# A change to a kernel

A Trainium2 kernel in Tile. Each change is traced through the code before it is run; then its result is given, and at the end why.

## The reference

~~~python
import jax, jax.numpy as jnp
from jax import lax
import numpy as np
D_MODEL = 2048
BATCH = 1
SEQ = 256
DEPTH = 2
GRID_W = 64
HEAD_DIM = 128
NA_HEADS = D_MODEL // HEAD_DIM
NA_WIN_ROWS = 8
NA_WIN_COLS = 16
DIL_GROUPS = ((128, 1), (512, 4), (2048, 16))
DIL_HEADS = 8
ROPE_THETA = 500000.0
ROPE_DIM = HEAD_DIM // 4
D_FF = 4 * D_MODEL
N_MIXERS = 2
BLOCK_Q = 128
EPS = 1e-6
NEG = -1e30
kernel_name = "hybrid_natten_dilated_encoder"
def rms_norm(x, g):
    xf = x.astype(jnp.float32)
    y = xf * lax.rsqrt(jnp.mean(xf * xf, axis=-1, keepdims=True) + EPS)
    return (y * g.astype(jnp.float32)).astype(x.dtype)
def sq_relu_mlp(h, w1, w2):
    return jnp.square(jax.nn.relu(h @ w1)) @ w2
def neighbourhood_attention(h, w_qkv, rpb, w_o):
    B, T, _ = h.shape
    rows = T // GRID_W
    kh = min(NA_WIN_ROWS, rows)
    kw = NA_WIN_COLS
    qkv = (h @ w_qkv).reshape(B, rows, GRID_W, 3, NA_HEADS, HEAD_DIM)
    q = qkv[:, :, :, 0] * (HEAD_DIM ** -0.5)
    k = qkv[:, :, :, 1]
    v = qkv[:, :, :, 2]
    cols = np.arange(GRID_W)
    col_start = np.clip(cols - kw // 2, 0, GRID_W - kw)
    col_mask = (cols[None, :] >= col_start[:, None]) & (cols[None, :] < col_start[:, None] + kw)
    col_idx = np.clip(cols[None, :] - cols[:, None] + NA_WIN_COLS - 1, 0, 2 * NA_WIN_COLS - 2)
    rpb_cols = rpb[:, :, col_idx].transpose(0, 2, 1, 3)
    mask = jnp.asarray(col_mask)[:, None, :]
    def one_row(r):
        rs = jnp.clip(r - kh // 2, 0, rows - kh)
        q_r = lax.dynamic_index_in_dim(q, r, axis=1, keepdims=False)
        k_r = lax.dynamic_slice_in_dim(k, rs, kh, axis=1)
        v_r = lax.dynamic_slice_in_dim(v, rs, kh, axis=1)
        row_off = rs + jnp.arange(kh) - r
        bias = jnp.take(rpb_cols, row_off + NA_WIN_ROWS - 1, axis=2)
        s = jnp.einsum('bqhd,brwhd->bhqrw', q_r, k_r).astype(jnp.float32)
        s = s + bias.astype(jnp.float32)[None]
        s = jnp.where(mask, s, NEG)
        p = jax.nn.softmax(s, axis=(-2, -1))
        return jnp.einsum('bhqrw,brwhd->bqhd', p.astype(v.dtype), v_r)
    out = lax.map(one_row, jnp.arange(rows))
    out = out.transpose(1, 0, 2, 3, 4).reshape(B, T, NA_HEADS * HEAD_DIM)
    return out @ w_o
def apply_partial_rotary(x, cos, sin):
    half = ROPE_DIM // 2
    x1 = x[..., :half]
    x2 = x[..., half:ROPE_DIM]
    return jnp.concatenate([x1 * cos - x2 * sin, x2 * cos + x1 * sin, x[..., ROPE_DIM:]], axis=-1)
def banded_attention(q, k, v, half):
    L, hd = q.shape[-2], q.shape[-1]
    lead = q.shape[:-2]
    nl = len(lead)
    qb = min(BLOCK_Q, L)
    nb = -(-L // qb)
    pad = nb * qb - L
    qp = jnp.pad(q, [(0, 0)] * nl + [(0, pad), (0, 0)]).reshape(*lead, nb, qb, hd)
    kp = jnp.pad(k, [(0, 0)] * nl + [(half, half + pad), (0, 0)])
    vp = jnp.pad(v, [(0, 0)] * nl + [(half, half + pad), (0, 0)])
    idx = np.arange(nb)[:, None] * qb + np.arange(qb + 2 * half)[None, :]
    kb = jnp.take(kp, idx, axis=-2)
    vb = jnp.take(vp, idx, axis=-2)
    qpos = np.arange(nb)[:, None] * qb + np.arange(qb)[None, :]
    kpos = idx - half
    valid = ((np.abs(kpos[:, None, :] - qpos[:, :, None]) <= half)
             & (kpos[:, None, :] >= 0) & (kpos[:, None, :] < L))
    s = jnp.einsum('...nqd,...nkd->...nqk', qp, kb).astype(jnp.float32)
    s = jnp.where(jnp.asarray(valid), s, NEG)
    lse = jax.nn.logsumexp(s, axis=-1)
    p = jnp.exp(s - lse[..., None])
    o = jnp.einsum('...nqk,...nkd->...nqd', p.astype(v.dtype), vb)
    o = o.reshape(*lead, nb * qb, hd)[..., :L, :]
    lse = lse.reshape(*lead, nb * qb)[..., :L]
    return o, lse
def dilated_attention(h, w_qkv, w_o):
    B, T, _ = h.shape
    G = len(DIL_GROUPS)
    qkv = (h @ w_qkv).reshape(B, T, G, 3, DIL_HEADS, HEAD_DIM)
    pos = jnp.arange(T, dtype=jnp.float32)
    inv_freq = ROPE_THETA ** (-jnp.arange(0, ROPE_DIM, 2, dtype=jnp.float32) / ROPE_DIM)
    ang = pos[:, None] * inv_freq[None, :]
    cos = jnp.cos(ang)[:, None, :].astype(h.dtype)
    sin = jnp.sin(ang)[:, None, :].astype(h.dtype)
    outs, lses = [], []
    for g, (window, dil) in enumerate(DIL_GROUPS):
        L = T // dil
        n_side = (window // 2) // dil
        def split(t):
            return t.reshape(B, L, dil, DIL_HEADS, HEAD_DIM).transpose(0, 3, 2, 1, 4)
        q = apply_partial_rotary(qkv[:, :, g, 0], cos, sin) * (HEAD_DIM ** -0.5)
        k = apply_partial_rotary(qkv[:, :, g, 1], cos, sin)
        v = qkv[:, :, g, 2]
        o, lse = banded_attention(split(q), split(k), split(v), n_side)
        outs.append(o.transpose(0, 3, 2, 1, 4).reshape(B, T, DIL_HEADS, HEAD_DIM))
        lses.append(lse.transpose(0, 3, 2, 1).reshape(B, T, DIL_HEADS))
    wts = jax.nn.softmax(jnp.stack(lses, axis=0), axis=0)
    o = jnp.einsum('gbth,gbthd->bthd', wts.astype(h.dtype), jnp.stack(outs, axis=0))
    return o.reshape(B, T, DIL_HEADS * HEAD_DIM) @ w_o
def setup_inputs(seed: int = 0) -> dict:
    key = jax.random.key(seed)
    ks = jax.random.split(key, 16)
    f32 = jnp.float32
    G = len(DIL_GROUPS)
    def w(k, shape, fan_in):
        return jax.random.normal(k, shape, f32) * (fan_in ** -0.5)
    def gain(k):
        return 1.0 + 0.02 * jax.random.normal(k, (D_MODEL,), f32)
    return {
        "x": jax.random.normal(ks[0], (BATCH, SEQ, D_MODEL), f32),
        "na_norm": gain(ks[1]),
        "na_wqkv": w(ks[2], (D_MODEL, 3 * NA_HEADS * HEAD_DIM), D_MODEL),
        "na_rpb": 0.1 * jax.random.normal(ks[3], (NA_HEADS, 2 * NA_WIN_ROWS - 1, 2 * NA_WIN_COLS - 1), f32),
        "na_wo": w(ks[4], (NA_HEADS * HEAD_DIM, D_MODEL), NA_HEADS * HEAD_DIM),
        "ffn0_norm": gain(ks[5]),
        "ffn0_w1": w(ks[6], (D_MODEL, D_FF), D_MODEL),
        "ffn0_w2": w(ks[7], (D_FF, D_MODEL), D_FF),
        "dil_norm": gain(ks[8]),
        "dil_wqkv": w(ks[9], (D_MODEL, G * 3 * DIL_HEADS * HEAD_DIM), D_MODEL),
        "dil_wo": w(ks[10], (DIL_HEADS * HEAD_DIM, D_MODEL), DIL_HEADS * HEAD_DIM),
        "ffn1_norm": gain(ks[11]),
        "ffn1_w1": w(ks[12], (D_MODEL, D_FF), D_MODEL),
        "ffn1_w2": w(ks[13], (D_FF, D_MODEL), D_FF),
        "final_norm": gain(ks[14]),
    }
def reference(x, na_norm, na_wqkv, na_rpb, na_wo, ffn0_norm, ffn0_w1, ffn0_w2,
              dil_norm, dil_wqkv, dil_wo, ffn1_norm, ffn1_w1, ffn1_w2, final_norm):
    mixer_norms = (na_norm, dil_norm)
    ffns = ((ffn0_norm, ffn0_w1, ffn0_w2), (ffn1_norm, ffn1_w1, ffn1_w2))
    for i in range(DEPTH):
        m = i % N_MIXERS
        hn = rms_norm(x, mixer_norms[m])
        if m == 0:
            x = x + neighbourhood_attention(hn, na_wqkv, na_rpb, na_wo)
        else:
            x = x + dilated_attention(hn, dil_wqkv, dil_wo)
        g, w1, w2 = ffns[i]
        x = x + sq_relu_mlp(rms_norm(x, g), w1, w2)
    return rms_norm(x, final_norm)
_drawn_inputs = setup_inputs
def setup_inputs(seed=0):
    import zlib
    import numpy as np
    out = dict(_drawn_inputs(seed))
    spreads = {}
    factors = {'na_norm': 7.214,
     'na_rpb': 2.717,
     'ffn0_norm': 2.935,
     'dil_norm': 8.0,
     'ffn1_norm': 12.824,
     'final_norm': 7.816}
    for name, (base, spread) in spreads.items():
        noise = np.random.default_rng([zlib.crc32(name.encode()), seed]).standard_normal(out[name].shape)
        drawn = base * np.exp(spread * noise) if base else spread * noise
        out[name] = __import__('jax').numpy.asarray(drawn.astype(out[name].dtype))
    for name, factor in factors.items():
        out[name] = (out[name] * factor).astype(out[name].dtype)
    return out
~~~

## The kernel

This version passes the check below. Parts that the changes do not touch are left out, as marked.

~~~python
from contextlib import ExitStack
import concourse.bass as bass
import concourse.tile as tile
from concourse import mybir
from concourse.masks import make_identity
from concourse._compat import with_exitstack
F32 = mybir.dt.float32
F32R = mybir.dt.float32r
AF = mybir.ActivationFunctionType
ALU = mybir.AluOpType
AX = mybir.AxisListType
P = 128
T = 256
D = 2048
KT = D // P
# ... lines 16 to 19 left out
SCALE = HD ** -0.5
GRID_W = 64
# ... lines 22 to 24 left out
    def __init__(self, kind, loads, quarters):
        self.kind = kind
        self.loads = loads
        self.quarters = quarters
        self.evac = []
        self.after = [[] for _ in range(4)]
        self.tasks = [[] for _ in range(4)]
        self.post = []
        self.hi, self.lo = [None] * 7, [None] * 7
@with_exitstack
def tile_encoder(ctx: ExitStack, tc: tile.TileContext, ins, out):
    nc = tc.nc
    const = ctx.enter_context(tc.tile_pool(name="const", bufs=1))
    xpool = ctx.enter_context(tc.tile_pool(name="xpool", bufs=4))
    opool = ctx.enter_context(tc.tile_pool(name="opool", bufs=4))
    wpool = ctx.enter_context(tc.tile_pool(name="wpool", bufs=3))
    hlpool = ctx.enter_context(tc.tile_pool(name="hlpool", bufs=4))
    small = ctx.enter_context(tc.tile_pool(name="small", bufs=4))
    psum = ctx.enter_context(tc.tile_pool(name="psum", bufs=1, space=bass.MemoryType.PSUM))
# ... lines 44 to 46 left out
    ident = const.tile([P, P], F32, name="ident")
# ... lines 48 to 51 left out
    gT = const.tile([P, 4, KT], F32, name="gT")
    namask = const.tile([P, GRID_W], F32, name="namask")
    banks = psum.tile([P, 8, 512], F32, name="banks")
    class Part:
        pool = guard = None
        def begin(self, name):
            self.end()
            self.name = name
            self.guard = tc.tile_pool(name=name, bufs=1, reuse_waits="tile")
            self.pool = self.guard.__enter__()
        def end(self):
            if self.guard is not None:
# ... lines 64 to 74 stand in the diff
        def acc(self):
            self.pair, self.order = (self.pair + 1) % 3, None
            return banks[:, 2 * self.pair:2 * self.pair + 2, :]
        def misc(self):
            if steps[now["i"]].kind == "a":
# ... lines 80 to 84 left out
    now = {"i": 0}
    ps = Banks()
    x_in = ins["x"].rearrange("(t p) d -> p t d", p=P)
    steps = []
    def load(i):
        if i >= len(steps):
            return
        s = steps[i]
        s.w = wpool.tile([P, 4, 512], F32, name="w", tag="w")
        if i:
            for src, lo, hi in s.loads:
                nc.sync.dma_start(s.w[:, lo:hi, :], src)
    def load_half(i, u):
        nc.sync.dma_start(steps[i].w[:, 2 * u:2 * u + 2, :], steps[i].loads[0][0][:, 2 * u:2 * u + 2, :])
    def subtract(engine, out, a, b):
        engine.tensor_tensor(out=out, in0=a, in1=b, op=ALU.subtract)
    def add(engine, out, a, b):
        engine.tensor_tensor(out=out, in0=a, in1=b, op=ALU.add)
    def two_parts(s, u):
        hi = hlpool.tile([P, 2, 512], F32R, name="wh", tag="wh")
        lo = hlpool.tile([P, 2, 512], F32R, name="wl", tag="wl")
        for a in range(2):
            s.hi[2 * u + a], s.lo[2 * u + a] = hi[:, a, :], lo[:, a, :]
        return hi, lo
# ... lines 109 to 114 left out
        elif n in (1, 3):
# ... lines 116 to 125 left out
    def prep_x(s, n):
        w = s.w
        if n == 0:
            t = s.sums = part.pool.tile([P, 3, 512], F32, name="sums", tag="sums", bufs=1)
# ... lines 130 to 142 left out
        else:
            hi, lo = two_parts(s, 0)
# ... lines 145 to 147 left out
    def split(dst_hi, dst_lo, src):
        nc.scalar.copy(dst_hi, src)
        nc.vector.tensor_tensor(out=dst_lo, in0=src, in1=dst_hi.bitcast(F32), op=ALU.subtract)
    def three(o, left, right, start, stop):
        nc.tensor.matmul(o, left[0], right[0], start=start, stop=False)
        nc.tensor.matmul(o, left[0], right[1], start=False, stop=False)
        nc.tensor.matmul(o, left[1], right[0], start=False, stop=stop)
    def gemm_cols(w, col, xT, nk, done):
        acc = {}
# ... lines 157 to 181 stand in the diff
        for j in range(2):
            def ev(j=j):
                b = part.pool.tile([P, 2, T], F32, name="b", tag="b", bufs=2)
                nc.scalar.copy(b, acc[j][:, :, T:])
# ... lines 186 to 192 stand in the diff
        xh, xl = xt[:, a, 0, ts_], xt[:, a, 1, ts_]
        three(o, (xh, xl), (s.hi[a], s.lo[a]), start, stop)
    def gemm_rows(w, col, xT, ks, acc, first_k, last_k):
        made = []
        for k in ks:
            def quarter(s, a, k=k):
                if k == first_k and a == 0:
                    pair = ps.acc()
                    for tb in range(2):
                        acc[tb] = pair[:, tb, :]
                for tb in range(2):
                    products(acc[tb], s, xT[k], a, slice(tb * P, (tb + 1) * P),
                             k == first_k and a == 0, k == last_k and a == 3)
            s = Step("a", [(block(w, k, col), 0, 4)], quarter)
            steps.append(s)
            made.append(s)
        return made
    def sum_banks():
        if ps.order is None:
            l = ps.pair
# ... lines 213 to 219 stand in the diff
    STD = {(0, 0): "2", (0, 1): "3", (1, 0): "4", (1, 1): "S"}
    def gemm_pair(w, cp, A, sums_of, order, finish, split_end=False):
        made, q = [], {}
        first_x = [n for n, o in enumerate(order) if o[0] == "x"]
# ... lines 224 to 232 stand in the diff
            if not q:
                q.update({k: banks[:, n, :] for k, n in sum_banks().items()})
            three(q[bank], a, b, bank not in touched, last)
            touched.add(bank)
        X = (("1", "A11", 2), ("2", "A12", 3), ("6", "S2", 6), ("7", "S3", 4), ("4", "A22", 0), ("3", "S4", 1),
             ("5", "S1", 5))
        for n, (kind, pair) in enumerate(order):
            k, u = pair // 2, pair % 2
            loads = [(w[k, 2 * cp + c].rearrange("p (a n) -> p a n", n=512)[:, 2 * u:2 * u + 2, :],
                      2 - 2 * c, 4 - 2 * c) for c in (1, 0)]
            if kind == "x":
                def quarter(s, m, pair=pair, n=n):
                    for bank, a, b in X[2 * m:2 * m + 2]:
                        product(bank, left(pair, a), (s.hi[b], s.lo[b]), n == first_x[-1] and bank in "1567")
            else:
                def quarter(s, m, pair=pair, n=n):
# ... lines 249 to 257 left out
        if split_end:
            ends = made[-2:]
            for e, s in enumerate(ends):
                def quarter(s, m, e=e):
                    tb, m = m // 2, m % 2
                    pair = order[len(order) - 2 + m][1]
                    for kk in range(2):
                        b = 2 * (1 - e) + kk
# ... lines 266 to 271 stand in the diff
                nc.scalar.copy(C[:, 0, :], q["1"])
                subtract(nc.vector, C[:, 1, :], q["6"], C[:, 0, :])
            elif m == 1:
# ... lines 275 to 283 stand in the diff
        C, own = q["C"][:, 2 * tb + c, :], q[STD[tb, c]]
        if (tb, c) == (1, 0):
            subtract(nc.vector, out, own, C)
# ... lines 287 to 294 stand in the diff
        def squares(self, c):
            for tb in range(2):
                junk = scratch([P, 512], "junk")
                nc.scalar.activation(junk, x[:, tb, c * 512:(c + 1) * 512], AF.Square,
                                     accum_out=self.ss[:, tb, c:c + 1])
        def transposes(self, c, half):
            self.tp = ps.misc()
            for a in range(2):
                kt = 4 * c + 2 * half + a
# ... lines 304 to 310 stand in the diff
                raw = scratch([P, 2, T], "gx")
# ... lines 312 to 318 stand in the diff
                src = self.tp[:, a % 2, :]
                hi, lo = xT[:, a, 0, :], xT[:, a, 1, :]
                if self.perm:
                    src = src.rearrange("p (j s r) -> p r s j", s=4, r=4)
                    hi = hi.rearrange("p (r s j) -> p r s j", s=4, r=4)
                    lo = lo.rearrange("p (r s j) -> p r s j", s=4, r=4)
                g = gT[:, self.n, 4 * c + a:4 * c + a + 1]
                if which == "hi":
# ... lines 327 to 336 left out
        def rstd(self):
# ... lines 338 to 341 left out
        def rows(self):
# ... lines 343 to 346 left out
        def rows_out(self):
            self.bc = small.tile([P, T], F32, name="rbc", tag="rbc", bufs=1)
            src, dst = self.bc_ps[:, 0, :], self.bc
            if self.perm:
                src = src.rearrange("p (j s r) -> p r s j", s=4, r=4)
                dst = dst.rearrange("p (r s j) -> p r s j", s=4, r=4)
            nc.vector.tensor_copy(dst, src)
        def cols(self):
            self.r_ps = ps.misc()
            for tb in range(2):
                nc.tensor.matmul(self.r_ps[:, 0, 2 * tb:2 * tb + 2], self.bc[:, tb * P:(tb + 1) * P],
                                 ident[:, 0:2], start=True, stop=True)
        def cols_out(self):
# ... lines 360 to 370 stand in the diff
        nc.scalar.copy(sums[:, 0], c)
        subtract(nc.vector, lo, raw, hi.bitcast(F32))
        subtract(nc.vector, sums[:, 1], c, sums[:, 0].bitcast(F32))
    def rsqrt_mean(ss):
        a = small.tile([P, 2], F32, name="ms", tag="ms", bufs=2)
        nc.vector.tensor_reduce(out=a, in_=ss, op=ALU.add, axis=AX.X)
        nc.vector.tensor_scalar(out=a, in0=a, scalar1=1.0 / D, scalar2=EPS, op0=ALU.mult, op1=ALU.add)
        r = small.tile([P, 2], F32, name="rstd", tag="rstd", bufs=2)
# ... lines 379 to 386 left out
    def add_rows(made, col_block, acc, norm, chunk_done):
        cs = slice(col_block * 512, (col_block + 1) * 512)
        for tb in range(2):
# ... lines 390 to 401 left out
    def at(i, pe=None, post=None, quarter=1):
        later.append((i, pe, post, quarter))
# ... lines 404 to 406 left out
    def pending_norm(get, bc):
        def chunk_done(step, c, delay=0, late=0):
            i = steps.index(step)
            for half in range(2):
                at(i + 1 + delay, lambda half=half: get().transposes(c, half), lambda half=half: get().parts(c, half),
                   quarter=1 + half + late)
            if c == NB - 1:
                at(i, None, lambda: get().rstd())
                if bc:
                    at(i + 2, lambda: get().rows(), lambda: get().rows_out())
# ... lines 417 to 425 stand in the diff
        lo = part.pool.tile([P, 2, 512], F32R, name="v", tag="mid", bufs=9)
        for tb in range(2):
            nc.scalar.activation(hi[:, tb, :], acc[tb], AF.Copy, scale=r[:, tb:tb + 1])
        for tb in range(2):
            nc.vector.scalar_tensor_tensor(out=lo[:, tb, :], in0=acc[tb], scalar=r[:, tb:tb + 1],
                                           in1=hi[:, tb, :].bitcast(F32), op0=ALU.mult, op1=ALU.subtract)
        return hi, lo
    class NaHeads:
        def __init__(self, c):
# ... lines 435 to 442 stand in the diff
                                          [[1, GRID_W], [31, 6], [1, GRID_W]]))
        def mask_bias(self):
            v = self.bias.rearrange("p h o c -> p (h o) c")
            nc.vector.tensor_tensor(out=v, in0=v, in1=namask.unsqueeze(1).to_broadcast([P, 24, GRID_W]),
                                    op=ALU.add)
        def qk(self, which):
            t = [part.pool.tile([P, 4, T], F32R, name="qk", tag="mid", bufs=9) for _ in range(2)]
            setattr(self, which, t)
            scale = SCALE if which == "q" else 1.0
            def done(zs):
                for z in zs:
                    nc.vector.scalar_tensor_tensor(
                        out=z, in0=z, scalar=scale, in1=n0.bc.unsqueeze(1).to_broadcast([P, 2, T]),
                        op0=ALU.mult, op1=ALU.mult)
# ... lines 457 to 464 stand in the diff
            for tb in range(2):
# ... lines 466 to 472 stand in the diff
                                        in1=self.bias[:, h, 2 - 2 * tb:6 - 2 * tb, ::-1], op=ALU.add)
            softmax(p)
            setattr(self, f"p{h}", p)
        def s2_pe(self, h):
            pt = ps.misc()
            self.pt = pt
            p = getattr(self, f"p{h}")
            for kt in range(2):
# ... lines 481 to 487 stand in the diff
            o = ps.misc()
# ... lines 489 to 500 stand in the diff
        nc.vector.tensor_reduce(out=m, in_=p, op=ALU.max, axis=AX.X, negate=True)
        z = small.tile([P, 2], F32, name="sum", tag="sum")
        for tb in range(2):
            nc.scalar.activation(p[:, tb, :], p[:, tb, :], AF.Exp, bias=m[:, tb:tb + 1],
                                 accum_out=z[:, tb:tb + 1])
        nc.vector.reciprocal(z, z)
# ... lines 507 to 532 stand in the diff
            made = gemm_rows(w, c * 512, xT, [k], accs[c], 0, nk - 1)
            if k == nk - 1:
                add_rows(made, c, accs[c], norm, chunk_done)
    def begin_norm(n, perm, pairs=()):
# ... lines 537 to 546 stand in the diff
            last = g == 3
            pairs2 = (3, 5) if last else (2, 3, 5)
            hT, sums = [None] * 4, {}
            def hidden(made, q, cp, hT=hT, sums=sums, pairs2=pairs2, last=last):
                i = steps.index(made[-1]) + 1
                def squared_relu(tb, n):
                    c = q["C"][:, 2 * tb + n, :]
                    nc.scalar.activation(c, c, AF.Relu, scale=norm.r[:, tb:tb + 1])
# ... lines 555 to 558 left out
                for r in range(4):
# ... lines 560 to 567 left out
                    def post(r=r, held=held):
# ... lines 569 to 588 left out
                def put(tb, c):
                    add(nc.vector, to(cp, tb, c), to(cp, tb, c), q[STD[tb, c]])
# ... lines 591 to 636 left out
    parts[len(steps)] = "attention"
# ... lines 638 to 648 left out
        for which, scale in (("q", SCALE), ("k", 1.0)):
# ... lines 650 to 656 left out
    class DilHeads:
        def __init__(self, hh):
            self.hh = hh
            self.q, self.k, self.v, self.sc = {}, {}, {}, {}
        def qk(self, which, g):
            dt = F32R if g == 0 else F32
            t = [part.pool.tile([P, 4, T], dt, name="qk", tag="mid", bufs=9) for _ in range(2 if g == 0 else 1)]
            getattr(self, which)[g] = t
# ... lines 665 to 671 stand in the diff
                nc.vector.tensor_tensor(out=o[:32], in0=o[:32], in1=sh, op=ALU.add)
            def parts(j, z):
                if g == 0:
                    split(t[0][:, 2 * j:2 * j + 2, :], t[1][:, 2 * j:2 * j + 2, :], z)
            def done(zs):
                late.append(lambda: turn(0, zs[0]))
                late.append(lambda: [turn(1, zs[1]), parts(0, zs[0])])
                late.append(lambda: parts(1, zs[1]))
            return done
        def v_out(self, g, acc):
            if g == 0:
                self.v[g] = split_v(acc, n2.r)
                return
            t = part.pool.tile([P, 2, 512], F32, name="v", tag="mid", bufs=9)
            self.v[g] = t
            for tb in range(2):
                nc.scalar.activation(t[:, tb, :], acc[tb], AF.Copy, scale=n2.r[:, tb:tb + 1])
# ... lines 689 to 709 left out
        def s2_pe(self, h):
            p = self.sc[h // 2][:, h % 2]
            self.pt = [ps.misc() for _ in range(2)]
            for tb in range(2):
                blk = slice(tb * P, (tb + 1) * P)
                for kt in range(2):
                    nc.tensor.transpose(self.pt[0][:, kt, blk], p[:, tb, kt * P:(kt + 1) * P], ident)
                for g in (1, 2):
                    nc.tensor.transpose(self.pt[1][:, g - 1, blk], p[:, tb, (g + 1) * P:(g + 2) * P], ident)
# ... lines 719 to 725 stand in the diff
        def s3_pe(self, h):
            o = ps.misc()
            self.o = o
            hi, lo, pT = getattr(self, f"pT{h}")
            hs = slice(h * P, (h + 1) * P)
            for kt in range(2):
                three(o[:, 0, :], [v[:, kt, hs] for v in self.v[0]], [hi[:, kt, :], lo[:, kt, :]], kt == 0, False)
# ... lines 733 to 737 left out
        def s3_post(self, h):
            if dil_oT[self.hh] is None:
                dil_oT[self.hh] = opool.tile([P, 4, 2, T], F32R, name="oT", tag="o")
            t = dil_oT[self.hh]
            src = self.o[:, 0, :].rearrange("p (r s j) -> p j s r", r=4, s=4)
            hi = t[:, h, 0, :].rearrange("p (j s r) -> p j s r", r=4, s=4)
            lo = t[:, h, 1, :].rearrange("p (j s r) -> p j s r", r=4, s=4)
# ... lines 745 to 750 left out
        H = DilHeads(hh)
        H.done = {}
# ... lines 753 to 773 left out
    class Final:
        perm = False
        def __init__(self):
            self.ss = small.tile([P, 2, NB], F32, name="ss", tag="ss", bufs=2)
            self.part = small.tile([P, 2], F32, name="part", tag="part", bufs=1)
            self.o_v = out.rearrange("(t p) d -> p t d", p=P)
        def load(self):
            self.g = xpool.tile([P, D], F32, name="gf", tag="xT")
            nc.scalar.dma_start(self.g, ins["final_norm"].to_broadcast([P, D]))
# ... lines 783 to 791 left out
        def squares(self, c):
            for tb in range(2):
                self.square(c, tb)
                self.times_gain(c, tb)
            if c == NB - 2:
                nc.vector.tensor_reduce(out=self.part, in_=self.ss[:, :, :NB - 1], op=ALU.add, axis=AX.X)
                nc.vector.tensor_scalar(out=self.part, in0=self.part, scalar1=1.0 / D, scalar2=EPS,
                                        op0=ALU.mult, op1=ALU.add)
        def finish(self, tb, put):
# ... lines 801 to 811 left out
            for c in range(NB):
                cs = slice(c * 512, (c + 1) * 512)
# ... lines 814 to 826 left out
    for i, pe, post, q in later:
        if pe is None:
            steps[i].post.append(post)
        else:
            steps[i].tasks[q].append((pe, post))
    for i, n, f in later_after:
        steps[i].after[n].append(f)
    def load_x(begin, end):
# ... lines 835 to 862 stand in the diff
            part.begin(parts[i])
        if i == 1:
            load(4)
        for n in range(4):
            s.quarters(s, n)
            for pe, post in s.tasks[n]:
                pe()
            for f in s.after[n]:
# ... lines 871 to 877 stand in the diff
                prep(i + 2, n)
            for pe, post in s.tasks[n]:
                post()
            if n == 1:
                run_late()
        for f in s.evac:
# ... lines 884 to 907 left out
    for tb in range(2):
# ... lines 909 to 939 left out
    ins = {
        name: nc.dram_tensor(f"in_{name}_dram", a.shape, mybir.dt.from_np(a.dtype), kind="ExternalInput").ap()
        for name, a in data.items()
    }
# ... lines 944 to 948 left out
~~~

## The check

Each version is built for the chip and then run in the instruction-level simulator with its race detector on. The run must end, and the outputs must be finite and agree with the reference within bounds. A version can fail by a data race, a semaphore race, a deadlock, NaN or inf, wrong values, a read of memory that it has not written, or a refusal by the build. The simulator fills memory that was never written with NaN and refuses most reads of bytes that still belong to an earlier tile. Tile gives a tile its slot at its first write; tiles of one tag take their slots in the order in which the code first writes them, while other ready work may be reordered; a deadlock over slots is found when the kernel is built.

## Change 1, to the kernel above

~~~diff
--- before.py
+++ after.py
@@ -64,11 +64,11 @@
                 self.guard.__exit__(None, None, None)
                 self.guard = None
     part = Part()
-    part.begin("attention")
+    part.begin("first")
     def scratch(shape, name):
         if part.name[0] == "f":
             return part.pool.tile(shape, F32, name=name, tag="t", bufs=2)
-        return part.pool.tile(shape, F32, name=name, tag="p", bufs=5)
+        return part.pool.tile(shape, F32, name=name, tag="p", bufs=6)
     class Banks:
         pair, single = 2, 1
         spare, order = [], None
@@ -157,25 +157,25 @@
         made = []
         for k in range(nk):
             def quarter(s, n, k=k):
-                if k == 0:
-                    if s is steps[0]:
-                        n = (0, 2, 1, 3)[n]
-                    if n % 2 == 0:
-                        acc[n // 2] = ps.acc()
-                    js, parts = range(n // 2 * 2, n // 2 * 2 + 2), range(n % 2 * 2, n % 2 * 2 + 2)
-                elif steps.index(s) < 3:
-                    js, parts = range(4), (n,)
+                if k == 0 and n < 2:
+                    acc[n] = ps.acc()
+                if k == nk - 1:
+                    js, high, low = (n // 2 * 2, n // 2 * 2 + 1), ((0, 1, 2, 3), ())[n % 2], ((), (0, 1, 2, 3))[n % 2]
+                elif k == 0:
+                    js = (n % 2 * 2, n % 2 * 2 + 1)
+                    high, low = ((range(4), ()), ((), range(4)))[n // 2]
                 else:
-                    js, parts = (n,), range(4)
-                for j in js:
-                    o = acc[j // 2][:, j % 2, :]
-                    cs = slice(j * P, (j + 1) * P)
-                    for a in parts:
-                        nc.tensor.matmul(o, s.hi[a][:, cs], xT[k][:, a].rearrange("p h t -> p (h t)"),
+                    two = (n % 2 * 2, n % 2 * 2 + 1)
+                    js, high, low = range(4), (two, ())[n // 2], ((), two)[n // 2]
+                for a in high:
+                    for j in js:
+                        nc.tensor.matmul(acc[j // 2][:, j % 2, :], s.hi[a][:, j * P:(j + 1) * P],
+                                         xT[k][:, a].rearrange("p h t -> p (h t)"),
                                          start=k == 0 and a == 0, stop=False)
-                    for a in parts:
-                        nc.tensor.matmul(o[:, :T], s.lo[a][:, cs], xT[k][:, a, 0, :],
-                                         start=False, stop=k == nk - 1 and a == 3)
+                for a in low:
+                    for j in js:
+                        nc.tensor.matmul(acc[j // 2][:, j % 2, :T], s.lo[a][:, j * P:(j + 1) * P],
+                                         xT[k][:, a, 0, :], start=False, stop=k == nk - 1 and a == 3)
             s = Step("a", [(block(w, k, col), 0, 4)], quarter)
             steps.append(s)
             made.append(s)
@@ -186,7 +186,7 @@
                 z = part.pool.tile([P, 2, T], F32, name="z", tag="z", bufs=2)
                 nc.vector.tensor_tensor(out=z, in0=acc[j][:, :, :T], in1=b, op=ALU.add)
                 acc[("z", j)] = z
-            made[-1].evac.append(ev)
+            (made[-1].evac if j else made[-1].after[1]).append(ev)
         made[-1].post.append(lambda: done([acc[("z", j)] for j in range(2)]))
         return made
     def products(o, s, xt, a, ts_, start, stop):
@@ -213,7 +213,7 @@
             a, b = (l + 1) % 3, (l + 2) % 3
             ps.order = [2 * a, 2 * a + 1, 2 * b, 2 * b + 1, 6, 7, 2 * l, 2 * l + 1]
         order, ps.order = ps.order, ps.order[4:] + ps.order[:4]
-        ps.spare = order[4:]
+        ps.spare = order[4:] * (2 if now["i"] == 0 else 1)
         ps.taken = {q: order[n] for n, q in enumerate(("2", "4", "S", "3", "1", "6", "7", "5"))}
         return ps.taken
     QUARTERS = (0, 0), (1, 0), (1, 1), (0, 1)
@@ -224,9 +224,10 @@
         touched = set()
         def left(pair, which):
             t, u = A[pair // 2], 2 * (pair % 2)
-            if which in ("S2", "S3", "S4"):
+            names = ("S3", "S2", "S4", "S1")[:sums_of[pair].shape[2]] if pair in sums_of else ()
+            if which in names:
                 c = sums_of[pair]
-                return [c[:, h, ("S3", "S2", "S4").index(which), :] for h in range(2)]
+                return [c[:, h, names.index(which), :] for h in range(2)]
             a, ts_ = {"A11": (0, 0), "A12": (1, 0), "S1": (0, 1), "A21": (0, 1), "A22": (1, 1)}[which]
             return [t[:, u + a, h, ts_ * P:(ts_ + 1) * P] for h in range(2)]
         def product(bank, a, b, last):
@@ -266,6 +267,14 @@
                         a = (("A11", "A12"), ("A21", "A22"))[tb][kk]
                         product(STD[tb, e], left(pair, a), (ends[m].hi[b], ends[m].lo[b]), m == 1 and kk == 1)
                 s.quarters = quarter
+        if made[0] is steps[0]:
+            def arriving(s, m):
+                kk, c = m % 2, m // 2
+                for tb in range(2):
+                    a = (("A11", "A12"), ("A21", "A22"))[tb][kk]
+                    b = 2 * (1 - c) + kk
+                    product(STD[tb, c], left(order[0][1], a), (s.hi[b], s.lo[b]), False)
+            made[0].quarters = arriving
         def begin(m):
             if m == 0:
                 C = q["C"] = part.pool.tile([P, 4, 512], F32, name="C", tag="C")
@@ -275,9 +284,10 @@
                 subtract(nc.vector, q["C"][:, 2, :], q["C"][:, 1, :], q["7"])
             elif m == 2:
                 add(nc.vector, q["C"][:, 1::2, :], q["C"][:, 1:3, :], q["5"].unsqueeze(1).to_broadcast([P, 2, 512]))
-        s = made[first_x[-1] + 1]
-        for m in range(3):
-            s.after[0 if s is made[-1] else m].append(lambda m=m: begin(m))
+        if first_x:
+            s = made[first_x[-1] + 1]
+            for m in range(3):
+                s.after[0 if s is made[-1] else m].append(lambda m=m: begin(m))
         finish(made, q)
         return made
     def last_sum(q, tb, c, out):
@@ -287,8 +297,8 @@
         else:
             add(nc.vector, out, C, own)
     class Norm:
-        def __init__(self, n, perm, pairs=()):
-            self.n, self.perm = n, perm
+        def __init__(self, n, perm, pairs=(), keep=False):
+            self.n, self.perm, self.keep = n, perm, keep
             self.pairs, self.sums = pairs, {}
             self.xT = [None] * NB
             self.ss = small.tile([P, 2, NB], F32, name="ss", tag="ss", bufs=2)
@@ -304,7 +314,7 @@
                 for tb in range(2):
                     nc.tensor.transpose(self.tp[:, a, tb * P:(tb + 1) * P], x[:, tb, kt * P:(kt + 1) * P], ident)
         def parts(self, c, half):
-            if half == 0:
+            if self.xT[c] is None:
                 self.xT[c] = xpool.tile([P, 4, 2, T], F32R, name="xT", tag="xT")
             xT = self.xT[c]
             if 2 * c + half in self.pairs:
@@ -312,7 +322,8 @@
                 for a in range(2):
                     k = 4 * c + 2 * half + a
                     nc.scalar.activation(raw[:, a, :], self.tp[:, a, :], AF.Copy, scale=gT[:, self.n, k:k + 1])
-                self.sums[2 * c + half] = part.pool.tile([P, 2, 3, P], F32R, name="xs", tag="xs", bufs=len(self.pairs))
+                self.sums[2 * c + half] = part.pool.tile([P, 2, 3 + self.keep, P], F32R, name="xs", tag="xs",
+                                                              bufs=len(self.pairs))
                 sums_and_parts(raw, xT, half, self.sums[2 * c + half])
                 return
             for which, a in [(which, 2 * half + a) for which in ("hi", "lo") for a in range(2)]:
@@ -360,11 +371,12 @@
             self.r = small.tile([P, 2], F32, name="rstd", tag="rstd", bufs=2)
             nc.vector.tensor_copy(self.r, self.r_ps[:, 0, 0:4].rearrange("p (t u) -> p t u", u=2)[:, :, 0])
     def sums_and_parts(raw, t, half, sums):
-        c = scratch([P, 3, P], "c")
+        c = scratch([P, sums.shape[2], P], "c")
         a11, a21, a12, a22 = raw[:, 0, :P], raw[:, 0, P:], raw[:, 1, :P], raw[:, 1, P:]
+        s1 = c[:, 3, :] if sums.shape[2] == 4 else a21
         subtract(nc.vector, c[:, 0, :], a11, a21)
-        subtract(nc.vector, a21, a21, a22)
-        subtract(nc.vector, c[:, 1, :], a11, a21)
+        subtract(nc.vector, s1, a21, a22)
+        subtract(nc.vector, c[:, 1, :], a11, s1)
         subtract(nc.vector, c[:, 2, :], a12, c[:, 1, :])
         hi, lo = (t[:, 2 * half:2 * half + 2, h, :] for h in range(2))
         nc.scalar.copy(hi, raw)
@@ -417,9 +429,10 @@
                 if get().perm:
                     at(i + 3, lambda: get().cols(), lambda: get().cols_out())
         return chunk_done
-    norms = [Norm(0, False), None, None, None]
+    V_PAIRS = (3, 5, 6, 7)
+    norms = [Norm(0, False, V_PAIRS, True), None, None, None]
     n0 = norms[0]
-    na_oT = [None] * 4
+    vo = [None] * 4
     rpb = ins["rpb"]
     def split_v(acc, r):
         hi = part.pool.tile([P, 2, 512], F32R, name="v", tag="mid", bufs=9)
@@ -435,8 +448,7 @@
             self.c = c
         def load_bias(self, h):
             if h == 0:
-                pool, tag = ((opool, "o"), (part.pool, "bias"))[self.c % 2]
-                self.bias = pool.tile([P, 4, 6, GRID_W], F32, name="bias", tag=tag)
+                self.bias = part.pool.tile([P, 4, 6, GRID_W], F32, name="bias", tag="bias", bufs=2)
             for e in range(2):
                 nc.sync.dma_start(self.bias[e * GRID_W:(e + 1) * GRID_W, h],
                                   bass.AP(rpb.tensor, (self.c * 4 + h) * RPB + (5 - e) * 31 - 48,
@@ -457,8 +469,6 @@
                 for j, z in enumerate(zs):
                     split(t[0][:, 2 * j:2 * j + 2, :], t[1][:, 2 * j:2 * j + 2, :], z)
             return done
-        def v_out(self, acc):
-            self.v = split_v(acc, n0.r)
         def s1_pe(self, h):
             s = ps.misc()
             self.s = s
@@ -466,7 +476,7 @@
                 three(s[:, tb, :], [q[:, h, tb * P:(tb + 1) * P] for q in self.q],
                       [k[:, h, :] for k in self.k], True, True)
         def s1_post(self, h):
-            p = part.pool.tile([P, 2, T], F32, name="p", tag="p", bufs=5)
+            p = part.pool.tile([P, 2, T], F32, name="p", tag="p", bufs=6)
             for tb in range(2):
                 nc.vector.tensor_tensor(out=p[:, tb, :].rearrange("p (r c) -> p r c", c=GRID_W),
                                         in0=self.s[:, tb, :].rearrange("p (r c) -> p r c", c=GRID_W),
@@ -481,7 +491,7 @@
                 for tb in range(2):
                     nc.tensor.transpose(pt[:, kt, tb * P:(tb + 1) * P], p[:, tb, kt * P:(kt + 1) * P], ident)
         def s2_post(self, h):
-            t = [part.pool.tile([P, 2, T], F32R, name="pT", tag="p", bufs=5) for _ in range(2)]
+            t = [part.pool.tile([P, 2, T], F32R, name="pT", tag="p", bufs=6) for _ in range(2)]
             split(t[0], t[1], self.pt)
             setattr(self, f"pT{h}", t)
         def s3_pe(self, h):
@@ -489,12 +499,10 @@
             self.o = o
             pT = getattr(self, f"pT{h}")
             for kt in range(2):
-                three(o[:, 0, :], [v[:, kt, h * P:(h + 1) * P] for v in self.v], [t[:, kt, :] for t in pT],
-                      kt == 0, kt == 1)
+                three(o[:, 0, :], [vo[self.c][:, h, i, kt * P:(kt + 1) * P] for i in range(2)],
+                      [t[:, kt, :] for t in pT], kt == 0, kt == 1)
         def s3_post(self, h):
-            if na_oT[self.c] is None:
-                na_oT[self.c] = opool.tile([P, 4, 2, T], F32R, name="oT", tag="o")
-            t = na_oT[self.c]
+            t = vo[self.c]
             split(t[:, h, 0, :], t[:, h, 1, :], self.o[:, 0, :])
     def softmax(p):
         m = small.tile([P, 2], F32, name="m", tag="m")
@@ -507,26 +515,43 @@
         for tb in range(2):
             nc.vector.tensor_scalar(out=p[:, tb, :], in0=p[:, tb, :], scalar1=z[:, tb:tb + 1], scalar2=None,
                                     op0=ALU.mult)
-    wqkv = ins["na_wqkv"]
-    NA_TASKS = ("s1", 0), ("s1", 1), ("s2", 0), ("s1", 2), ("s3", 0), ("s2", 1), ("s1", 3), ("s3", 1), \
-        ("s2", 2), ("s3", 2), ("s2", 3), ("s3", 3)
-    for c in range(4):
-        H = NaHeads(c)
-        H.done = {}
-        for n, which in enumerate("qk"):
-            made = gemm_cols(wqkv, n * D + c * 512, n0.xT, 4, lambda zs, H=H, which=which: H.done[which](zs))
-            made[-1].evac.insert(0, lambda H=H, which=which: H.done.__setitem__(which, H.qk(which)))
-        i = steps.index(made[0])
-        for h in range(4):
-            at(i + h - (2 if c else 1), None, lambda H=H, h=h: H.load_bias(h))
-        acc = {}
-        made = gemm_rows(wqkv, 2 * D + c * 512, n0.xT, range(4), acc, 0, 3)
-        made[-1].evac.append(lambda H=H, acc=acc: H.v_out(acc))
-        i = steps.index(made[0])
-        at(i, None, H.mask_bias)
-        for n, (task, h) in enumerate(NA_TASKS):
-            at(i + 1 + n, lambda H=H, h=h, task=task: getattr(H, task + "_pe")(h),
-               lambda H=H, h=h, task=task: getattr(H, task + "_post")(h))
+    NA_TASKS = ("s1", 0), ("s1", 1), ("s1", 2), ("s2", 0), ("s1", 3), ("s2", 1), ("s3", 0), ("s2", 2), \
+        ("s3", 1), ("s2", 3), ("s3", 2), ("s3", 3)
+    def first_attention(w):
+        def values(made, q, cp):
+            def put(tb, n, src):
+                if vo[2 * cp + n] is None:
+                    vo[2 * cp + n] = opool.tile([P, 4, 2, T], F32R, name="vo", tag="o")
+                hi, lo = (vo[2 * cp + n][:, :, h, tb * P:(tb + 1) * P] for h in range(2))
+                src = src.rearrange("p (h d) -> p h d", h=4)
+                r = n0.r[:, tb:tb + 1]
+                nc.scalar.activation(hi, src, AF.Copy, scale=r)
+                nc.vector.scalar_tensor_tensor(out=lo, in0=src, scalar=r, in1=hi.bitcast(F32),
+                                               op0=ALU.mult, op1=ALU.subtract)
+            for m, (tb, n) in enumerate(QUARTERS):
+                def whole(tb=tb, n=n):
+                    C = q["C"][:, 2 * tb + n, :]
+                    last_sum(q, tb, n, C)
+                    put(tb, n, C)
+                made[-1].after[m].append(whole if cp else lambda tb=tb, n=n: put(tb, n, q[STD[tb, n]]))
+        for cp, pairs, order in ((0, (), range(8)), (1, V_PAIRS, (0, 3, 5, 1, 6, 2, 7, 4))):
+            gemm_pair(w[:, 8:12], cp, n0.xT, n0.sums, ff_order(pairs, order),
+                      lambda made, q, cp=cp: values(made, q, cp))
+        parts[len(steps)] = "attention"
+        for c in range(4):
+            H = NaHeads(c)
+            H.done = {}
+            i = len(steps)
+            for n, which in enumerate("qk"):
+                made = gemm_cols(w, n * D + c * 512, n0.xT, 4, lambda zs, H=H, which=which: H.done[which](zs))
+                made[-1].evac.insert(0, lambda H=H, which=which: H.done.__setitem__(which, H.qk(which)))
+            for h in range(4):
+                at(i + h, None, lambda H=H, h=h: H.load_bias(h))
+            at(i + 6, None, H.mask_bias)
+            for n, (task, h) in enumerate(NA_TASKS):
+                u = n * 16 // 12
+                at(i + 9 + u // 2, lambda H=H, h=h, task=task: getattr(H, task + "_pe")(h),
+                   lambda H=H, h=h, task=task: getattr(H, task + "_post")(h), quarter=1 + 2 * (u % 2))
     def out_rows(w, xT, nk, norm, chunk_done, order):
         accs = [{} for _ in range(NB)]
         for c, k in order:
@@ -537,10 +562,12 @@
         norms[n] = Norm(n, perm, pairs)
         return pending_norm(lambda: norms[n], n == 2)
     FF_PAIRS = (2, 4, 6)
+    parts = {}
     def ff_order(pairs, order=range(8)):
         return [("x" if k in pairs else "s", k) for k in order]
-    parts = {len(steps) + 9: "feed-forward"}
-    out_rows(ins["na_wo"], na_oT, 4, lambda: norms[1], begin_norm(1, False, FF_PAIRS),
+    first_attention(ins["na_wqkv"])
+    parts[len(steps) + 9] = "feed-forward"
+    out_rows(ins["na_wo"], vo, 4, lambda: norms[1], begin_norm(1, False, FF_PAIRS),
              [(c, k) for c in range(3) for k in range(3)] + [(c, 3) for c in range(3)] + [(3, k) for k in range(4)])
     def ffn(norm, w1, w2, next_norm, next_done):
         for g in range(4):
@@ -665,7 +692,7 @@
             a, b = rope[which]
             def turn(j, z):
                 o = z if g == 0 else t[0][:, 2 * j:2 * j + 2, :]
-                sh = part.pool.tile([32, 2, T], F32, name="sh", tag="p", bufs=5)
+                sh = part.pool.tile([32, 2, T], F32, name="sh", tag="p", bufs=6)
                 nc.vector.stream_shuffle(sh, z[:32], SWAP)
                 nc.vector.tensor_tensor(out=sh, in0=sh, in1=b.unsqueeze(1).to_broadcast([32, 2, T]), op=ALU.mult)
                 nc.vector.tensor_tensor(out=o, in0=z, in1=a.unsqueeze(1).to_broadcast([P, 2, T]), op=ALU.mult)
@@ -719,7 +746,7 @@
         def s2_post(self, h):
             pT = part.pool.tile([P, 4, T], F32R, name="dpT", tag="mid", bufs=9)
             hi, lo = pT[:, 0:2, :], pT[:, 2:4, :]
-            t = part.pool.tile([P, 2, T], F32, name="dpTd", tag="p", bufs=5)
+            t = part.pool.tile([P, 2, T], F32, name="dpTd", tag="p", bufs=6)
             split(hi, lo, self.pt[0])
             nc.scalar.copy(t, self.pt[1])
             setattr(self, f"pT{h}", (hi, lo, t))
@@ -835,28 +862,47 @@
         nc.sync.dma_start(x[:, :, begin:end], x_in[:, :, begin:end])
     nc.scalar.dma_start(gT, ins["gains"].rearrange("p (n k) -> p n k", k=KT))
     load(0)
-    for u in range(2):
-        load_x(256 * u, 256 * (u + 1))
-        load_half(0, u)
+    def load_first(c, begin, end):
+        src, lo, hi = steps[0].loads[1 - c]
+        nc.sync.dma_start(steps[0].w[:, lo + begin:lo + end, :], src[:, begin:end, :])
+    for a in range(2):
+        load_x(P * a, P * (a + 1))
+        load_first(0, a, a + 1)
+    load_first(1, 0, 2)
+    load_x(256, 512)
+    load(1)
     load_x(512, 1024)
-    load(1)
+    load(2)
     load_x(1024, 1536)
-    load(2)
     load_x(1536, 2048)
     nc.scalar.dma_start(namask, ins["namask"])
-    for half in range(2):
-        n0.transposes(0, half)
-        n0.parts(0, half)
-        prep(0, 1 + 2 * half)
+    def keep_busy(n):
+        for i in range(n):
+            nc.tensor.transpose(banks[:, 5, i % 4 * P:(i % 4 + 1) * P], ident, ident)
+    hi, lo = two_parts(steps[0], 1)
+    hi2, lo2 = two_parts(steps[0], 0)
+    xT0 = n0.xT[0] = xpool.tile([P, 4, 2, T], F32R, name="xT", tag="xT")
+    tp = banks[:, 6, :].rearrange("p (a t) -> p a t", t=T)
+    keep_busy(14)
+    for a in range(2):
+        for tb in range(2):
+            nc.tensor.transpose(tp[:, a, tb * P:(tb + 1) * P], x[:, tb, a * P:(a + 1) * P], ident)
+        keep_busy((8, 4)[a])
+        g = gT[:, 0, a:a + 1]
+        nc.scalar.activation(xT0[:, a, 0, :], tp[:, a, :], AF.Copy, scale=g)
+        nc.vector.scalar_tensor_tensor(out=xT0[:, a, 1, :], in0=tp[:, a, :], scalar=g,
+                                       in1=xT0[:, a, 0, :].bitcast(F32), op0=ALU.mult, op1=ALU.subtract)
+        split(hi[:, a], lo[:, a], steps[0].w[:, 2 + a])
+    split(hi2, lo2, steps[0].w[:, 0:2])
     load(3)
-    for c in range(1, 4):
-        for half in range(2):
-            steps[c - 1].tasks[int(c > 1) + half].insert(0, (lambda c=c, half=half: n0.transposes(c, half),
-                                                lambda c=c, half=half: n0.parts(c, half)))
+    for n in range(1, 8):
+        c, half = n // 2, n % 2
+        steps[(n - 1) // 2].tasks[(n - 1) % 2 * 2].append((lambda c=c, half=half: n0.transposes(c, half),
+                                                           lambda c=c, half=half: n0.parts(c, half)))
     for c in range(NB):
-        steps[(0, 1, 1, 2)[c]].post.append(lambda c=c: n0.squares(c))
-    steps[2].post.append(n0.rstd)
-    steps[3].tasks[3].append((n0.rows, n0.rows_out))
+        steps[c].post.append(lambda c=c: n0.squares(c))
+    steps[3].post.append(n0.rstd)
+    steps[17].tasks[1].append((n0.rows, n0.rows_out))
     for i, s in enumerate(steps):
         now["i"] = i
         if i in parts:
@@ -871,7 +917,7 @@
                 f()
             if i == 0 and n in (1, 2):
                 prep(1, 2 * n - 1)
-            elif i in (1, 2):
+            elif i in (1, 2) and steps[i + 2].kind != "x":
                 if n == 2:
                     prep(i + 2, 1)
             elif i and n < 3:
~~~

### Trace

1. The hunks in order.
   - Part "first" replaces the opening "attention"; tag "p" grows from 5 to 6 slots.
   - `gemm_cols` gets a new matmul order, and the j=0 evacuation moves to `after[1]`.
   - `ps.spare` is doubled at step 0.
   - `left` gains "S1" in `sums_of`; `gemm_pair` gains `arriving` and an `if first_x` guard.
   - `Norm` gains `keep`, with sums of width 4.
   - `vo` replaces `na_oT` and the separate V tiles; bias moves to tag "bias" with 2 slots.
   - V is now made by two `gemm_pair` calls (steps 0 to 15); the NA tasks and their timing change.
   - The preamble changes: `load_first`, `keep_busy` (bank 5), `tp` (bank 6), new transposes, later `rstd` and `rows`.

2. Banks of the first product. `ps.order` is None and `pair = 2`, so l=2, a=0, b=1, and the order is [0,1,2,3,6,7,4,5]. "2","4","S","3" take banks 0 to 3; the spare list is [6,7,4,5] twice. cp=0 has no "x" step, so banks 6,7,4,5 hold no sums. Seven transposes, n=1..7, run in steps (n-1)//2 = 0,0,1,1,2,2,3. Does a list of 8 suffice? Yes: 7 uses, all before step 8 resets it. The first comes in `tasks[0]` of step 0, after quarter 0 has called `sum_banks`. Bank 6 is reused after `tp`, and Tile orders that against the reads. Bank 5 from `keep_busy` is never read, and its output has the dtype of `ident`, as a transpose requires.

3. `arriving`. `loads` holds (c=1, 0, 2) and (c=0, 2, 4). `load_first(0, a, a+1)` takes `loads[1]` and fills w[:, 2+a]; `load_first(1, 0, 2)` fills w[:, 0:2]. `two_parts(steps[0], 1)` binds hi[2], hi[3], and the split of w[:, 2+a] writes them; hi2 binds hi[0], hi[1].
   - Quarters: m=0 has kk=0, c=0, b=2; m=1 b=3; m=2 c=1, b=0; m=3 b=1. These match.
   - Banks "2" and "4" start at m=0, "3" and "S" at m=2, each once through `touched`. In every bank the start precedes its other products, so the Trainium skill's PSUM rule (a first matmul clears the whole bank's bits) does no harm.
   - A slice of xT0 for a=0 or 1 is written by the preamble before its use.

4. Are pairs of xT ready? `n0.xT[0]` is preset and `parts` now tests `is None`, so half 1 of c=0 keeps that tile. Pair n is made in step (n-1)//2 and first used in step n: pair 1 in step 0, pair 7 in step 3. With `keep`, S1 goes to c[:, 3, :] and a21 stays whole, which cp=0 needs because it multiplies the plain A21 of every pair. The index order S3,S2,S4,S1 agrees with c[0..3]. For a width of 3, `names` drops "S1" and the overwritten A21 place is read, as the feed-forward needs. Closed.

5. cp=1. `ps.order` is now [6,7,4,5,0,1,2,3]: "2":6, "4":7, "S":4, "3":5, "1":0, "6":1, "7":2, "5":3. Pairs 3,5,6,7 are "x" at positions 1,2,4,6, so `first_x[-1]` = 6 and the begin step is made[7], the last one. All three begins go to `after[0]`, appended before `finish` appends `whole`, so C exists first. `last_sum` writes C in place. Banks 0 to 3 were read by `put` in step 7, and Tile orders the rewrite. The body of the "s" quarter is left out; `put` follows `QUARTERS`, and the order inside that quarter cannot be confirmed from the printed lines.

6. V and `n0.r`. `rstd` is in `steps[3].post`, after squares(3); `put` first runs in step 7. `put` writes [P,4,128] at tb*P, with tokens on partitions. `s3_pe` reads vo[c][:, h, i, kt*P:(kt+1)*P], the same bytes. `s3_post` then overwrites only head h with O, after the matmuls that `self.o` depends on. No other head's V is touched. All four "o" slots hold `vo`, and bias no longer needs one.

7. `gemm_cols`. At k=0, n=0 takes acc[0] and n=1 acc[1].
   - n=0: j 0,1 high, a=0 starts; n=1: j 2,3 high; n=2,3: low, after the starts.
   - Middle k: n=0 a 0,1 high for all j; n=1 a 2,3; n=2,3 the lows.
   - Last k: n=0 j 0,1 high, n=1 j 0,1 low. So acc[0] is complete when `after[1]` runs ev(0).

   Each (j,a) is multiplied once. Pairs rotate 0,1 / 2,0 / 1,2; the reused pair 0 is evacuated in step k=3 before the next gemm.

8. Timing of the heads. Rows run at step 17 and q's `done` at 19, so `bc` is there. With c at i=16+8c, bias loads end at i+3, the mask is at i+6 and tasks run from i+9 to i+16; k is done at i+7. The next q tiles come at i+11; 8 "mid" slots of 9 can be needed. Bias of c+2 loads at i+16, and the last reader of c's bias is at i+11. vo[2] finishes in step 48 and is read at 50; vo[3] finishes at 56 and is first read at 57, where "feed-forward" begins. `out_rows` has nine earlier steps, 48 to 56, on k<3.

9. Could "p" deadlock? p0,p1,p2 live; s2(0) frees p0 by its transposes and adds two (4); p3 makes 5; s2(1) frees p1 and adds two: 6, exactly the slots. s3(0) frees two. It fits. In "first", `scratch` takes "t" because the name starts with "f"; raw and c fit its two slots.

10. Weight slots. w has three: load(3) stands after all splits of w0. hi (u=1) is allocated and written first, and is also last read first, at m=1. `steps[i + 2].kind != "x"` is true for steps 3 and 4, both "s". The lines preparing step 2 are left out.

11. Space, per partition, of "attention": w 24576, hi/lo 32768, xT 32768, o 32768, x 16384 (its shape inferred), ident, gT, namask 1024, rbc 1024; the sum is 141312. Mid 36864, p 12288, b 4096, z 4096, bias 12288 make 69632. Together that is 210944, against about 212992 from the Trainium skill's SBUF page (≈208 KiB usable). Small tiles add about 1,800 bytes. The constants of lines 48 to 51 are left out; about 1,900 bytes remain for them and the small tiles, so a refusal cannot be excluded. "first" holds sums 6144, hs and ls 12288 each, xs 16384, t 4096, C 8192, which is below that.

12. Names: `parts` and `ff_order` are bound before `first_attention` is called; `w[:, 8:12]` is the V third of 12 column blocks, provided the layout (left out) is the one that `gemm_pair` indexes.

13. Weighing: no printed line gives a fault. The riskiest access is `s3_post` overwriting V in `vo`, closed by its dependence on `self.o` for the same head. The remaining doubt is space in "attention". The forecast is a pass.

Verdict before the run: it passes the check (chance of passing: 75 in 100).

### Result

The version passed the check.

## Why change 1 passed

A near version gave wrong values:

~~~text
output 0 (1, 256, 2048): relative error 1.093e+00 (under 2e-2 is asked for); farthest at (0, 203, 1925): 27.35283660888672 for -13.541366577148438
~~~

From that version to this one:

~~~diff
--- before.py
+++ after.py
@@ -225,7 +225,8 @@
         def left(pair, which):
             t, u = A[pair // 2], 2 * (pair % 2)
-            if which in ("S2", "S3", "S4"):
+            names = ("S3", "S2", "S4", "S1")[:sums_of[pair].shape[2]] if pair in sums_of else ()
+            if which in names:
                 c = sums_of[pair]
-                return [c[:, h, ("S3", "S2", "S4").index(which), :] for h in range(2)]
+                return [c[:, h, names.index(which), :] for h in range(2)]
             a, ts_ = {"A11": (0, 0), "A12": (1, 0), "S1": (0, 1), "A21": (0, 1), "A22": (1, 1)}[which]
             return [t[:, u + a, h, ts_ * P:(ts_ + 1) * P] for h in range(2)]
@@ -297,6 +298,6 @@
             add(nc.vector, out, C, own)
     class Norm:
-        def __init__(self, n, perm, pairs=()):
-            self.n, self.perm = n, perm
+        def __init__(self, n, perm, pairs=(), keep=False):
+            self.n, self.perm, self.keep = n, perm, keep
             self.pairs, self.sums = pairs, {}
             self.xT = [None] * NB
@@ -322,5 +323,6 @@
                     k = 4 * c + 2 * half + a
                     nc.scalar.activation(raw[:, a, :], self.tp[:, a, :], AF.Copy, scale=gT[:, self.n, k:k + 1])
-                self.sums[2 * c + half] = part.pool.tile([P, 2, 3, P], F32R, name="xs", tag="xs", bufs=len(self.pairs))
+                self.sums[2 * c + half] = part.pool.tile([P, 2, 3 + self.keep, P], F32R, name="xs", tag="xs",
+                                                              bufs=len(self.pairs))
                 sums_and_parts(raw, xT, half, self.sums[2 * c + half])
                 return
@@ -370,9 +372,10 @@
             nc.vector.tensor_copy(self.r, self.r_ps[:, 0, 0:4].rearrange("p (t u) -> p t u", u=2)[:, :, 0])
     def sums_and_parts(raw, t, half, sums):
-        c = scratch([P, 3, P], "c")
+        c = scratch([P, sums.shape[2], P], "c")
         a11, a21, a12, a22 = raw[:, 0, :P], raw[:, 0, P:], raw[:, 1, :P], raw[:, 1, P:]
+        s1 = c[:, 3, :] if sums.shape[2] == 4 else a21
         subtract(nc.vector, c[:, 0, :], a11, a21)
-        subtract(nc.vector, a21, a21, a22)
-        subtract(nc.vector, c[:, 1, :], a11, a21)
+        subtract(nc.vector, s1, a21, a22)
+        subtract(nc.vector, c[:, 1, :], a11, s1)
         subtract(nc.vector, c[:, 2, :], a12, c[:, 1, :])
         hi, lo = (t[:, 2 * half:2 * half + 2, h, :] for h in range(2))
@@ -428,5 +431,5 @@
         return chunk_done
     V_PAIRS = (3, 5, 6, 7)
-    norms = [Norm(0, False, V_PAIRS), None, None, None]
+    norms = [Norm(0, False, V_PAIRS, True), None, None, None]
     n0 = norms[0]
     vo = [None] * 4
~~~

The place that could most easily have broken is the A21 block of `n0.xT` for pairs 3, 5, 6 and 7. `sums_and_parts` forms S1 = A21 - A22, and in the near version `subtract(nc.vector, a21, a21, a22)` does it inside `raw`. `nc.scalar.copy(hi, raw)` and the `lo` subtraction then store S1 where `xT` should hold A21.

A caller that multiplies those pairs only through `X` never asks for A21. Here the same `n0.xT` also feeds `gemm_pair` with cp=0, whose pairs are all "s", and the `gemm_cols` calls for q and k, which use all 256 columns as plain activations. With S1 in A21's place, V of the first two column blocks and q and k are wrong in tokens 128 to 255.

This version writes S1 to a fourth block, `s1 = c[:, 3, :] if sums.shape[2] == 4 else a21`, so `raw` stays whole, and `left` takes "S1" from `names`. The near version's message, finite values with relative error 1.093 and the farthest at token 203, fits: 203 lies in the second half, though attention may spread the error. The deciding rule comes from the code: bytes that a plain reader still needs must not be overwritten by a derived sum.

On a chip. No chip run of this version is shown, and a pass in the simulator leaves that open.

The trace in hindsight. The forecast was right. Step 4 decided it: "a21 stays whole, which cp=0 needs"; it named cp=0 but not the q and k products, which need the same bytes. Step 10 is right that u=1 is last read first: `arriving` reads b=2 at m=0 and b=3 at m=1, so u=1 is last read at m=1 and u=0 at m=3. Step 8 counts too many "mid" slots with 8: `("s1", 3)`, the last reader of q and k of c, runs at i+11, before k of c+1 is written at i+15, so at most 6 are live at once; the conclusion that 9 suffice holds. Steps 5, 10, 11 and 12 rested on left-out lines (the "s" quarter, the preparation, constants, `block` layout). The result settles the doubt over space and the build.

To carry over. When a transform overwrites part of an operand in place, list every product that reads that operand, and check that each one wants the overwritten form, whenever a change gives the operand a new plain reader.
